# A change to a kernel

A Trainium2 kernel in Tile. Each change is traced through the code before it is run; then its result is given, and at the end why.

## The inputs

From the reference program:

~~~python
D_MODEL = 1024
BATCH = 1
SEQ = 1024
DEPTH = 1
MLA_HEADS = 8
QK_NOPE = 64
QK_ROPE = 32
V_HEAD = 64
Q_LORA = 256
KV_LORA = 128
ROPE_THETA = 10000.0
Q_BLOCK = 128
MLA_WIDTH = MLA_HEADS * V_HEAD
RWKV_HEADS = 8
RWKV_HEAD = 64
RWKV_WIDTH = RWKV_HEADS * RWKV_HEAD
DECAY_LORA = 64
A_LORA = 64
GATE_LORA = 128
GN_EPS = 64e-5
N_BRANCHES = 2
MIX_WIDTH = MLA_WIDTH + RWKV_WIDTH
FFN_HIDDEN = 2816
CONV_WIDTH = 3
NORM_EPS = 1e-6
MLA_COLS = Q_LORA + KV_LORA + QK_ROPE
RWKV_COLS = 3 * RWKV_WIDTH + A_LORA + 2 * DECAY_LORA + 2 * GATE_LORA
GATE_COLS = N_BRANCHES * D_MODEL
IN_COLS = MLA_COLS + RWKV_COLS + GATE_COLS
N_MIXERS = 4
D_FF = 4 * D_MODEL
RMS_EPS = 1e-6
CONV_KERNEL = 31
SHORT_CONV = 3
FOX_HEADS = 16
FOX_HEAD_DIM = D_MODEL // FOX_HEADS
GLA_HEADS = 4
GLA_DK = D_MODEL // 2
GLA_DV = D_MODEL
GLA_DK_HEAD = GLA_DK // GLA_HEADS
GLA_DV_HEAD = GLA_DV // GLA_HEADS
GLA_GATE_RANK = 16
GLA_TAU = 16.0
GLA_CHUNK = 64
_drawn_inputs = setup_inputs
def setup_inputs(seed=0):
    out = dict(first_inputs(seed))
    for name, value in second_inputs(seed + 1).items():
        if name != "x":
            out[name + "_2"] = value
    return out
def setup_inputs(seed=0):
    import zlib
    import numpy as np
    out = dict(_drawn_inputs(seed))
    spreads = {}
    factors = {'b_gate': 3.178,
     'q_a_norm_g': 8.0,
     'kv_a_norm_g': 8.0,
     'qn_norm_g': 8.0,
     'qr_norm_g': 8.0,
     'kn_norm_g': 8.0,
     'kr_norm_g': 8.0,
     'w2': 64.0,
     'a0': 14.144,
     'ln_x_b': 30.069,
     'ffn_conv_b': 19.98,
     'a_b_in_2': 67.212,
     'a_conv_b_2': 59.531,
     'a_ln_b_2': 86.914,
     'a_b_out_2': 60.801,
     'a2': 3.703,
     'k_k': 24.317,
     'k_a': 8.0,
     'r_k': 4.833,
     'ln_x_g': 8.0,
     'norm_ffn_g': 5.502,
     'mix_norm_2': 26.4,
     'mlp_norm_2': 3.738,
     'a_ln_g_2': 32.294}
    for name, (base, spread) in spreads.items():
        noise = np.random.default_rng([zlib.crc32(name.encode()), seed]).standard_normal(out[name].shape)
        drawn = base * np.exp(spread * noise) if base else spread * noise
        out[name] = __import__('jax').numpy.asarray(drawn.astype(out[name].dtype))
    for name, factor in factors.items():
        out[name] = (out[name] * factor).astype(out[name].dtype)
    return out
~~~

## The kernel

This version passes the check below. Parts that the changes do not touch are left out, as marked.

~~~python
import math
from contextlib import contextmanager
from itertools import zip_longest
import numpy as np
import concourse.bass as bass
import concourse.tile as tile
from concourse import mybir
F32 = mybir.dt.float32
F32R = mybir.dt.float32r
BF16 = mybir.dt.bfloat16
I32 = mybir.dt.int32
AF = mybir.ActivationFunctionType
# ... lines 13 to 17 left out
D = 1024
NF = 22
NM = 32
# ... lines 21 to 28 left out
PAR = {}
_n = 0
for _name, _w in [
    ("g_mix", 8), ("g_ffn", 8), ("g_mix2", 8), ("g_mlp", 8), ("b_gate", 16), ("q_a", 2), ("kv_a", 1),
    ("qn", 1), ("kn", 1), ("mup", 16), ("mun", 16), ("a0", 4), ("k_k", 4), ("k_a", 4), ("r_k", 4),
    ("fw", 66), ("fb", 22), ("ab_in", 16), ("cw", 248), ("cb", 8), ("al_g", 8), ("al_b", 8),
# ... lines 35 to 38 left out
CON = {"ident": 0, "trif": 128, "trib": 256, "maskf": 384, "maskb": 512, "bones": 640, "invf": 768, "rev": 784}
NCON = 912
BRO = {"qr": (0, 32), "kr": (32, 32), "lng": (64, 512), "lnb": (576, 512)}
# ... lines 42 to 44 left out
class Builder:
# ... lines 46 to 49 left out
    def pool(self, name, bufs=1, space=None):
        kw = {"name": name, "bufs": bufs, "reuse_waits": "tile"}
        if space is not None:
# ... lines 53 to 56 left out
    def par(self, name, i=0, p0=0, p1=128):
        o, _ = PAR[name]
        return self.par_t[p0:p1, o + i:o + i + 1]
    def con(self, name, w=128):
        o = CON[name]
        return self.con_t[:, o:o + w]
    def act(self, out, in_, func=AF.Copy, scale=1.0, bias=None, accum=None):
        kw = {}
        if bias is not None:
            kw["bias"] = bias
# ... lines 67 to 83 stand in the diff
        nc = self.nc
        eng = nc.gpsimd if pool else nc.vector
        eng.tensor_tensor(out=out, in0=src, in1=hi.bitcast(F32), op=ALU.subtract)
    def weight(self, src, w=1024, pool=False):
        nc = self.nc
        raw = self.wraw.tile([128, 1024], F32, name="raw", tag="raw")
        nc.sync.dma_start(out=raw[:, :w], in_=src)
# ... lines 91 to 94 left out
    def mm3(self, ps, lh, ll, rh, rl, first, last):
        mm = self.nc.tensor.matmul
        mm(ps, lh, rh, start=first, stop=False)
        mm(ps, lh, rl, start=False, stop=False)
        mm(ps, ll, rh, start=False, stop=last)
    def lin_cm(self, ps, hl, acts, half, k0=0, w0=0):
# ... lines 101 to 105 left out
    def lin_tm(self, ps, hls, acts, i, c0, w):
        n = len(acts)
        half, j = divmod(i, 4)
# ... lines 109 to 114 left out
    def split(self, src, act, g=None, pool=False):
        nc = self.nc
        if g is None:
            self.act(act[:, 0, :], src)
            self.low(act[:, 1, :], src, act[:, 0, :], pool)
        else:
            self.act(act[:, 0, :], src, scale=g)
            nc.vector.scalar_tensor_tensor(out=act[:, 1, :], in0=src, scalar=g, in1=act[:, 0, :].bitcast(F32),
                                           op0=ALU.mult, op1=ALU.subtract)
    def rsqrt(self, tp, v, scale, eps, shape, tag, eng=None, op=ALU.add):
        eng = eng or self.nc.vector
        a, b, r = [tp.tile(shape, F32, name=tag + n, tag=tag + n, bufs=2) for n in "abr"]
        eng.tensor_scalar(out=a, in0=v, scalar1=scale, scalar2=eps, op0=ALU.mult, op1=op)
        i = lambda t: t.bitcast(I32)
        eng.tensor_scalar(out=i(r), in0=i(a), scalar1=-0.5, scalar2=float(0x5F375A86), op0=ALU.mult, op1=ALU.add)
        for _ in range(3):
            eng.tensor_tensor(out=b, in0=r, in1=r, op=ALU.mult)
            eng.tensor_tensor(out=b, in0=b, in1=a, op=ALU.mult)
            eng.tensor_scalar(out=b, in0=b, scalar1=-0.5, scalar2=1.5, op0=ALU.mult, op1=ALU.add)
            eng.tensor_tensor(out=r, in0=r, in1=b, op=ALU.mult)
        return r
    def norm(self, xs, gname, actp, tmp, tag="act", bufs=4):
        nc = self.nc
        acts = [[None, None] for _ in range(8)]
        for half in range(2):
            xn = []
            for j in range(4):
                x = xs(4 * half + j) if callable(xs) else xs[4 * half + j]
                junk = tmp.tile([128, 1024], BF16, name="junk", tag="junk", bufs=1)
                ss = tmp.tile([128, 1], F32, name="ss", tag="ss", bufs=4)
                self.act(junk, x, AF.Square, accum=ss)
                r = self.rsqrt(tmp, ss, 1.0 / D, 1e-6, [128, 1], "nr")
                t = tmp.tile([128, 1056], F32, name="t4", tag="t4", bufs=bufs)[:, :1024]
                nc.vector.tensor_scalar(out=t, in0=x, scalar1=r, scalar2=None, op0=ALU.mult)
                xn.append(t)
            for k in range(8):
                ps = self.ps.tile([128, 512], F32, name="ps", tag="ps")
                for j in range(4):
                    nc.tensor.transpose(ps[:, j * 128:(j + 1) * 128], xn[j][:, k * 128:(k + 1) * 128], self.ident)
                a = actp.tile([128, 2, 512], F32R, name="act", tag=tag)
                self.split(ps, a, self.par(gname, k))
                acts[k][half] = a
        return acts
    def phase_in(self):
        nc, d = self.nc, self.d
        with self.pool("inact", 16) as actp, self.pool("intmp") as tmp, \
# ... lines 161 to 163 left out
            o, _ = PAR["mup"]
            nc.vector.tensor_tensor(out=al, in0=self.par_t[:, o:o + 16], in1=self.par_t[:, o + 16:o + 32], op=ALU.add)
            nc.vector.tensor_scalar(out=al, in0=al, scalar1=-1.0, scalar2=1.0, op0=ALU.mult, op1=ALU.add)
            self.alo = tmp.tile([128, 1024], F32, name="alo")
            with self.pool("whl", 4) as self.whl, self.pool("prep") as tp:
                self.t4 = lambda: tp.tile([128, 1056], F32, name="t4", tag="t4", bufs=6)
                big = []
                def xs(i):
                    if i % 3 == 0:
                        big.append(tp.tile([128, 3072], F32, name="xl", tag="qk", bufs=2))
# ... lines 174 to 178 left out
                for _ in self.in_first(tp):
                    next(work, None)
                for _ in work:
                    pass
            with self.pool("whl", 3) as self.whl, self.pool("strm") as tp:
                self.t4 = lambda: tp.tile([128, 1056], F32, name="t4", tag="t4", bufs=9)
                self.in_streams(tp)
    def in_tile(self, m):
        nc = self.nc
        hl = self.weight(self.d["w_r"][m])
        cp = self.t4()
        nc.gpsimd.memset(cp[:, 0:1], 0.0)
        nc.gpsimd.memset(cp[:, 1025:1026], 0.0)
        for half in range(2):
            ps = self.ps.tile([128, 512], F32, name="ps", tag="ps")
            self.lin_cm(ps, hl, self.acts, half)
            self.act(cp[:, 1 + 512 * half:513 + 512 * half], ps)
        u = self.t4()[:, :1024]
        nc.vector.tensor_scalar(out=u, in0=cp[:, 1:1025], scalar1=self.al[:, m:m + 1], scalar2=None, op0=ALU.mult)
        nc.vector.scalar_tensor_tensor(out=u, in0=cp[:, 0:1024], scalar=self.par("mup", m), in1=u,
                                       op0=ALU.mult, op1=ALU.add)
        nc.vector.scalar_tensor_tensor(out=u, in0=cp[:, 2:1026], scalar=self.par("mun", m), in1=u,
                                       op0=ALU.mult, op1=ALU.add)
# ... lines 202 to 204 left out
    def in_first(self, tp):
        nc, d = self.nc, self.d
        bank = self.bank
        for dr in range(2):
# ... lines 209 to 216 left out
            tri = self.con("trib" if dr else "trif")
            for i in range(8):
# ... lines 219 to 222 left out
                self.act(sg, ps, AF.Sigmoid)
# ... lines 224 to 230 left out
        for dr in range(2):
            u = self.in_tile(14 + dr)
            self.act(u, u, AF.Sigmoid)
# ... lines 234 to 238 left out
    def in_gate(self, m):
        hl = self.weight(self.d["w_g"][m])
        g = self.t4()[:, :1024]
        for half in range(2):
            ps = self.ps.tile([128, 512], F32, name="ps", tag="ps")
            self.lin_cm(ps, hl, self.acts, half)
            self.act(g[:, half * 512:half * 512 + 512], ps, AF.Sigmoid, bias=self.par("b_gate", m))
        self.nc.sync.dma_start(out=self.gates[m], in_=g)
    def in_streams(self, tp):
        rk = self.in_rk(0)
        m = 8
        for p in range(4):
# ... lines 251 to 258 left out
            for _ in range((1, 1, 2, 4)[p]):
# ... lines 260 to 264 left out
    def in_keys(self, tp, p, r, k):
# ... lines 266 to 268 left out
        sel = self.con("bones")[:, 0:128:64]
        hs = lambda t, j: t[:, j * 512:j * 512 + 512]
        t4 = lambda: self.t4()[:, :1024]
        a2 = tp.tile([128, 128], F32, name="a2", tag="a2", bufs=1)
        nc.sync.dma_start(out=a2[64:128], in_=d["a2"][:, p * 128:p * 128 + 128])
        A = t4()
        for j in range(2):
            ps = bank()
            nc.tensor.matmul(ps, a2[64:128], hs(self.alo, j)[64:128], start=True, stop=True)
            self.act(hs(A, j), ps, AF.Sigmoid, bias=self.par("a0", p))
        kk = t4()
        self.act(kk, k, AF.Square, scale=self.par("k_k", p))
        ps = bank()
        for i in range(8):
            nc.tensor.matmul(ps[:, 2 * i:2 * i + 2], kk[:, i * 128:(i + 1) * 128], sel, start=True, stop=True)
        rs = self.rsqrt(tp, ps[:, 0:16], 1.0, 1e-24, [128, 16], "kr", op=ALU.max)
        for j in range(2):
            ps = bank(4, 128)
            for i in range(4):
                for h in range(2):
                    c = 8 * j + 2 * i + h
                    nc.tensor.matmul(ps[h * 64:h * 64 + 64, i], bc(rs[:, c:c + 1], [128, 64]), self.ident, start=True, stop=True)
            stt(out=hs(kk, j), in0=hs(k, j), scalar=self.par("k_k", p), in1=ps.rearrange("p i t -> p (i t)"),
                op0=ALU.mult, op1=ALU.mult)
        km = t4()
        ts(out=km, in0=A, scalar1=1.0, scalar2=self.par("k_a", p), op0=ALU.subtract, op1=ALU.mult)
        stt(out=km, in0=km, scalar=1.0, in1=k, op0=ALU.add, op1=ALU.mult)
        tt(out=A, in0=kk, in1=A, op=ALU.mult)
        rk = k
        stt(out=rk, in0=r, scalar=self.par("r_k", p), in1=km, op0=ALU.mult, op1=ALU.mult)
        ps = bank()
# ... lines 300 to 303 left out
    def in_pair(self, tp, p, r, kk, bv, km):
# ... lines 305 to 308 left out
        for dr in range(2):
            step = -1 if dr else 1
            aa = tp.tile([128, 16, 64], F32, name="aa", tag="aa", bufs=2)
            for c0 in (0, 8):
                ch = lambda t: t[:, c0 * 64:c0 * 64 + 512].rearrange("p (c t) -> p c t", t=64)
                rows = slice(15 - c0, None if c0 else 7, -1) if dr else slice(c0, c0 + 8)
# ... lines 315 to 391 left out
    def in_merge(self, tp, p):
        nc = self.nc
        dx, dxt = self.dinv[p % 2, 0], self.dinv[p % 2, 1]
        for dr in range(2):
# ... lines 396 to 398 left out
            w1 = tp.tile([128, 16, 32], F32, name="w1", tag="w1")
# ... lines 400 to 424 left out
        for half in range(2):
# ... lines 426 to 478 left out
    def mla_prep(self, tp, cm, half):
# ... lines 480 to 486 left out
        for j, (a, n) in enumerate(parts):
            ss = tp.tile([128, 4], F32, name="ss3", tag="ss3", bufs=2)
# ... lines 489 to 492 left out
            rs = self.rsqrt(tp, ss, 1.0 / n, 1e-6, [128, 4], "cr")
            tt(out=cm[:, :, a:a + n], in0=cm[:, :, a:a + n], in1=bc(rs[:, :, None], [128, 4, n]), op=ALU.mult)
        kr = cm[:, :, 384:416]
        o, _ = BRO["kr"]
# ... lines 497 to 499 left out
        acts = []
# ... lines 501 to 532 left out
        rs = self.rsqrt(tp, qss, 1.0, 1e-6, [128, 4, 8, 3], "qr")
        o, _ = BRO["qr"]
# ... lines 535 to 545 left out
        for h in range(8):
            for j, (t, g) in enumerate(((q, gq), (k, self.par("kn")))):
                ps = pp.tile([128, 512], F32, name="ms", tag="ms")
                for i in range(4):
                    nc.tensor.transpose(ps[0:96, i * 128:(i + 1) * 128], t[:, i, h, :], self.ident)
# ... lines 551 to 555 left out
    def attn_setup(self, ap, heads):
        nc = self.nc
        self.qk = []
        for j in range(min(heads, 2)):
# ... lines 560 to 563 left out
            self.qk.append((qT, kT))
    def attn_load(self, h, ap):
        nc = self.nc
        raw = lambda: ap.tile([128, 512], F32, name="lq", tag="lq", bufs=2)
        for j, t in enumerate(self.qk[h % 2]):
# ... lines 569 to 580 left out
    def attn_sums(self, h, ap, pp):
# ... lines 582 to 586 left out
        for i in range(8):
            qq = slice(i * 128, i * 128 + 128)
            for c in range(2):
# ... lines 590 to 593 left out
                self.act(ps, ps, AF.Exp, bias=nm[:, i, c:c + 1], accum=es[:, i, c:c + 1])
# ... lines 595 to 602 left out
        tt(out=sm, in0=w[:, :, 0], in1=w[:, :, 1], op=ALU.add)
        self.act(sm, sm, AF.Ln)
        tt(out=sm, in0=mn, in1=sm, op=ALU.subtract)
        ps = pp.tile([128, 512], F32, name="as", tag="as", bufs=NAS)
        nc.tensor.transpose(ps[0:8, 0:128], sm, self.ident)
# ... lines 608 to 612 left out
    def attn_out(self, h, v, ap, pp):
# ... lines 614 to 616 left out
        for half in range(2):
# ... lines 618 to 634 left out
            tt(out=ob, in0=acc[0:64, :], in1=ob, op=ALU.add)
            nc.sync.dma_start(out=self.oab[h * 64:h * 64 + 64, c], in_=ob)
    def phase_rwkv(self, units=8, heads=8):
        nc = self.nc
        with self.pool("rw") as rp, self.pool("rt") as tp, self.pool("rps", 1, PSUM) as self.rpp, \
# ... lines 640 to 648 left out
            for g in range(9):
# ... lines 650 to 654 left out
                if g < heads:
                    v[g] = self.attn_load(g, ap)
                    both.append(self.attn_sums(g, ap, pp))
                if 0 < g <= heads:
                    both.append(self.attn_out(g - 1, v[g - 1], ap, pp))
                for _ in zip_longest(*both):
                    pass
    def rw_prep(self, g, rp, tp):
# ... lines 663 to 667 left out
        def load(t, src, q=slice(None)):
            nc.sync.dma_start(out=t[q].rearrange("k d q s t -> k (d q) (s t)"),
                              in_=src[:, :, q, 2 * g:2 * g + 2].rearrange("d q k s t -> k (d q) (s t)"))
# ... lines 671 to 673 left out
        load(bk, self.bkd)
        for h in range(2):
            load(lh[h], self.lhd, hb(h))
# ... lines 677 to 679 left out
        load(tb, self.tbd)
        for i in range(2):
            for dr in range(2):
                mask = self.con("maskb" if dr else "maskf")
# ... lines 684 to 690 left out
            for h in range(2):
                ps = bank(2, 4, 64)
                q = hb(h)
                for dr in range(2):
                    for p in range(4):
                        nc.tensor.transpose(ps[:, dr, p], bk[q, dr, p, i, :], self.ident[q, q])
                self.act(bkt[h][:, i], ps)
        return Z, lh, ab, bkt, tb
    def rw_scan(self, g, tp, Z, lh, ab, bkt, tb):
# ... lines 700 to 711 left out
        for i in range(2):
# ... lines 713 to 727 left out
            if g < 7 or i == 0:
# ... lines 729 to 731 left out
                tt(out=zt, in0=px, in1=zs, op=ALU.add)
# ... lines 733 to 743 left out
    def rw_out(self, od, tiles, g, tp, bank):
# ... lines 745 to 747 left out
        sm = tp.tile([128, 2, 8], F32, name="gs", tag="gs", bufs=2)
        va = tp.tile([128, 2, 8], F32, name="va", tag="va", bufs=2)
        for dr in range(2):
            nc.vector.tensor_reduce(out=sm[:, dr], in_=od[dr], axis=AX.X, op=ALU.add)
# ... lines 752 to 754 left out
            self.act(s2, od[dr], AF.Square)
            nc.vector.tensor_reduce(out=va[:, dr], in_=s2, axis=AX.X, op=ALU.add)
        rs = self.rsqrt(tp, va, 1.0 / 64, 64e-5, [128, 2, 8], "gr", pool)
        for dr in range(2):
            rows = slice(tiles[dr] * 128, tiles[dr] * 128 + 128)
            tt(out=od[dr], in0=od[dr], in1=bc(rs[:, dr, :, None], [128, 8, 64]), op=ALU.mult)
            y = od[dr].rearrange("p h e -> p (h e)")
            o, _ = BRO["lng"]
            tt(out=y, in0=y, in1=self.bro[:, o:o + 512], op=ALU.mult)
            vn = tp.tile([128, 8, 64], F32, name="vn", tag="vn")
            nc.sync.dma_start(out=vn.rearrange("p h e -> p (h e)"), in_=self.vt[rows, :])
            pool.tensor_tensor(out=vn, in0=vn, in1=bc(self.bon[:, tiles[dr], :, None], [128, 8, 64]), op=ALU.mult)
            o, _ = BRO["lnb"]
            tt(out=y, in0=y, in1=self.bro[:, o:o + 512], op=ALU.add)
            tt(out=od[dr], in0=od[dr], in1=vn, op=ALU.add)
            gl = tp.tile([128, 128], F32, name="gl", tag="gl")
            nc.sync.dma_start(out=gl, in_=self.dglo[dr][:, rows])
# ... lines 772 to 774 left out
            if g < 4:
                nc.sync.dma_start(out=self.obt[rows, :], in_=y)
                continue
            ot = tp.tile([128, 512], F32, name="ot", tag="vn")
            nc.sync.dma_start(out=ot, in_=self.obt[rows, :])
            pool.tensor_tensor(out=y, in0=y, in1=ot, op=ALU.add)
            po = bank(4, 128)
            for p in range(4):
                nc.tensor.transpose(po[:, p], y[:, p * 128:p * 128 + 128], self.ident)
            ob = tp.tile([128, 4, 128], F32, name="obs", tag="s2")
# ... lines 785 to 795 stand in the diff
        return self.banks.tile([128, 512], F32, name="ps", tag="ps", bufs=8)
# ... lines 797 to 802 stand in the diff
        out = []
        for o in (0, 512):
            hl = self.pair(own)
            self.act(hl[:, 0, :], raw[:, o:o + 512])
            self.low(hl[:, 1, :], raw[:, o:o + 512], hl[:, 0, :], pool)
            out.append(hl)
        return out
    def cols(self, ps, w, acts, k0=0):
        n = len(acts)
        for k in range(n):
            q, o = divmod(k0 + k, 4)
            h, a, c = w[q], acts[k], slice(o * 128, o * 128 + 128)
            self.mm3(ps, h[:, 0, c], h[:, 1, c], a[:, 0, :], a[:, 1, :], k == 0, k == n - 1)
    def rows(self, ps, ws, acts, j, n):
        t = slice(j * 128, j * 128 + 128)
        for k, (a, w) in enumerate(zip(acts, ws)):
# ... lines 819 to 832 stand in the diff
            for j in range(4):
                nc.tensor.transpose(ps[:, j * 128:(j + 1) * 128], xn[j][:, k * 128:(k + 1) * 128], self.ident)
            a = self.pair()
            self.split(ps, a, self.par(gname, k))
            acts.append(a)
        return acts
    def add_rows(self, i, n, ps):
        r = self.R[i][:, n * 512:n * 512 + 512]
        self.nc.vector.tensor_tensor(out=r, in0=ps, in1=r, op=ALU.add)
    def mix(self, half):
        nc, d = self.nc, self.d
        tt = nc.vector.tensor_tensor
        hc = slice(half * 512, half * 512 + 512)
        for i in range(4 * half, 4 * half + 4):
            nc.sync.dma_start(out=self.R[i], in_=d["x"][i * 128:(i + 1) * 128, :])
        oa = []
        for k in range(8):
            src = self.oab if k < 4 else self.obb
            t = self.half_tile()
            nc.sync.dma_start(out=t, in_=src[(k % 4) * 128:(k % 4) * 128 + 128, hc])
            a = self.pair(True)
            self.split(t, a)
            oa.append(a)
        gm = []
        for m in range(8):
            w = self.weight1(d["w_o"][m])
            y = []
            for b in range(2):
                g = self.half_tile()
                nc.sync.dma_start(out=g, in_=self.gates[b * 8 + m][:, hc])
                ps = self.bank2()
                self.cols(ps, w, oa[4 * b:4 * b + 4], 4 * b)
                tt(out=g, in0=ps, in1=g, op=ALU.mult)
                y.append(g)
            nc.gpsimd.tensor_tensor(out=y[0], in0=y[0], in1=y[1], op=ALU.add)
            a = self.pair()
            self.split(y[0], a)
            gm.append(a)
        ps = [[self.bank2() for _ in range(2)] for _ in range(4)]
        for k in range(8):
            w, a = self.weight1(d["w_merge"][k]), gm[k]
            for i in range(4):
                t = slice(i * 128, i * 128 + 128)
                for n in range(2):
                    self.mm3(ps[i][n], a[:, 0, t], a[:, 1, t], w[n][:, 0, :], w[n][:, 1, :], k == 0, k == 7)
# ... lines 878 to 893 stand in the diff
        for j in js:
            wg = self.weight1(d["w_gate"][j])
# ... lines 896 to 959 stand in the diff
        dg = []
        for k in range(n):
            if k % 4 == 0:
                dg.append(self.pair(True))
            for b in range(2):
# ... lines 965 to 971 stand in the diff
                g, w = dg[k // 4], slice(k % 4 * 128, k % 4 * 128 + 128)
                self.mm3(acc[h], g[:, 0, w], g[:, 1, w], hs[:, 0, k:k + 512], hs[:, 1, k:k + 512], k == 0, k == n - 1)
    def conf_conv(self, j, hp, acc, halves):
        nc = self.nc
        np, ne = CONV[j]
        w = lambda k: self.par("cw", k * 8 + j)
        o, n = halves[0] * 512, len(halves) * 512
        t = self.cv[j][:, o:o + n]
        for k in range(np):
            x = hp[:, o + k:o + k + n]
            if k == 0:
                self.act(t, x, AF.Identity, scale=w(0), bias=self.par("cb", j))
            else:
                p = self.ph.tile([128, 1024], F32, name="tap", tag="tap", bufs=2)[:, :n]
                self.act(p, x, scale=w(k))
                nc.gpsimd.tensor_tensor(out=t, in0=p, in1=t, op=ALU.add)
        for h in halves:
            a, c = acc[h], slice(h * 512, h * 512 + 512)
            for k in range(np + ne, TAPS):
                x = hp[:, h * 512 + k:h * 512 + k + 512]
                if k == np:
                    nc.vector.tensor_scalar(out=a, in0=x, scalar1=w(k), scalar2=None, op0=ALU.mult)
                else:
                    nc.vector.scalar_tensor_tensor(out=a, in0=x, scalar=w(k), in1=a, op0=ALU.mult, op1=ALU.add)
            t = self.cv[j][:, c]
            nc.vector.tensor_tensor(out=t, in0=a, in1=t, op=ALU.add)
    def conf_mean(self, j, halves):
        for h in halves:
            self.nc.tensor.matmul(self.mean[h], self.ones, self.cv[j][:, h * 512:h * 512 + 512], start=j == 0, stop=j == 7)
    def conf_normed(self, half):
# ... lines 1002 to 1004 left out
        z, zr = self.bank2(), self.bank2()
        for j in range(8):
            t = self.cv[j][:, c]
            tt(out=t, in0=t, in1=self.mean[half], op=ALU.subtract)
            q = self.half_tile()
            self.act(q, t, AF.Square)
            nc.tensor.matmul(z, self.ones, q, start=j == 0, stop=j == 7)
        v = self.half_tile()
        self.act(v, z)
# ... lines 1014 to 1020 stand in the diff
        for j in range(8):
            t = self.cv[j][:, c]
            tt(out=t, in0=t, in1=zr, op=ALU.mult)
            self.act(t, t, AF.Silu, scale=self.par("al_g", j), bias=self.par("al_b", j))
            a = self.pair(True)
# ... lines 1026 to 1040 stand in the diff
        self.split(self.par_t[:, o:o + n], self.cw)
        bo = self.pair(True).bitcast(F32)
        nc.sync.dma_start(out=bo, in_=d["a_bo"].to_broadcast([128, 1024]).rearrange("p (a e) -> p a e", a=2))
        for i in range(8):
            r = self.R[i].rearrange("p (a e) -> p a e", a=2)
# ... lines 1046 to 1057 stand in the diff
            if j < 6:
                self.conf_conv(j, hp, acc, (0, 1))
            else:
                self.conf_conv(j, hp, acc, (0,))
                if j == 7:
                    self.conf_mean(7, (0,))
                    ws = [self.weight2(d["a_out"][k], False, k % 2) for k in range(8)]
                    la = self.conf_normed(0)
# ... lines 1066 to 1072 stand in the diff
    def phase(self, name, raw, whl, nsg, npair):
        self.nsg, self.npair = nsg, npair
        with self.pool(name, 1) as self.ph, self.pool("raw", raw) as self.wraw:
            if whl:
                with self.pool("whl", whl) as self.whl:
                    yield
# ... lines 1079 to 1123 stand in the diff
        b.lhd = dp.tile([2, 4, 128, 16, 128], F32, name="lhd")
        b.bkd = dp.tile([2, 4, 128, 16, 128], F32, name="bkd")
        b.tbd = dp.tile([2, 4, 128, 16, 64], F32, name="tbd")
        b.gates = [dp.tile([128, 1024], F32, name=f"gates{i}") for i in range(16)]
        b.dglo = [dp.tile([128, 1024], F32, name=f"dglo{i}") for i in range(2)]
        b.oab = dp.tile([512, 1024], F32, name="oab")
        b.obb = dp.tile([512, 1024], F32, name="obb")
        b.obt = dp.tile([1024, 512], F32, name="obt")
        b.dmat = dp.tile([2, 128, 32, 32], F32, name="dmat")
        b.doff = dp.tile([2, 2, 2, 32, 16, 32], F32, name="doff")
        b.dinv = dp.tile([2, 2, 128, 32, 32], F32, name="dinv")
# ... lines 1135 to 1140 stand in the diff
            b.pe = ep.tile([128, 2, 16, 4], F32, name="pe")
            b.phase_in()
            b.phase_rwkv()
        with b.pool("res") as res:
            b.R = [res.tile([128, 1024], F32, name=f"R{i}") for i in range(8)]
            b.tail()
def layout(inp):
# ... lines 1148 to 1152 left out
    def rows(w):
        return np.ascontiguousarray(w.reshape(w.shape[0] // 128, 128, w.shape[1]))
    def cols(v):
        return np.ascontiguousarray(v.reshape(-1, 128).T)
# ... lines 1157 to 1163 left out
    par = {n: None for n in PAR}
    for n, src in (("g_mix", "norm_mix_g"), ("g_ffn", "norm_ffn_g"), ("g_mix2", "mix_norm_2"), ("g_mlp", "mlp_norm_2"),
                   ("b_gate", "b_gate"), ("q_a", "q_a_norm_g"), ("kv_a", "kv_a_norm_g"), ("a0", "a0"), ("k_k", "k_k"),
                   ("k_a", "k_a"), ("r_k", "r_k"), ("fb", "ffn_conv_b"), ("ab_in", "a_b_in_2"), ("cb", "a_conv_b_2"),
                   ("al_g", "a_ln_g_2"), ("al_b", "a_ln_b_2")):
        par[n] = cols(L(src))
    one = np.ones(64, np.float32)
    for n, src in (("qn", "qn_norm_g"), ("kn", "kn_norm_g")):
        par[n] = np.concatenate([L(src), one])[:, None]
    mu = rw_order(L("shift_mu"))
    par["mup"], par["mun"] = cols(mu[0]), cols(mu[1])
    par["fw"] = np.concatenate([cols(t) for t in L("ffn_conv_w")], axis=1)
    par["cw"] = np.concatenate([cols(t) for t in L("a_conv_w_2")], axis=1)
    par_a = np.ascontiguousarray(np.concatenate([par[n] for n in PAR], axis=1))
# ... lines 1178 to 1182 left out
    con = np.zeros((128, NCON), np.float32)
    con[:, 0:128] = np.eye(128)
    con[:, 128:256] = np.where(c64 & (s <= t), -EM05, 0.0)
    con[:, 256:384] = np.where(c64 & (s >= t), -EM05, 0.0)
    con[:, 384:512] = np.where(a_cols, s < t, s <= t)
    con[:, 512:640] = np.where(a_cols, s < t, s <= 63 - t)
    con[:, 640:768] = c64
    con[:, 784:912] = c64 & (s + t == 63)
    con[:, 768:784] = (np.float32(10000.0) ** (-np.arange(0, 32, 2, dtype=np.float32) / np.float32(32))).astype(np.float32)
    return {
        "x": np.ascontiguousarray(f("x")[0]),
        "pos": np.ascontiguousarray(f("positions")[0].reshape(8, 128).T),
        "par": par_a,
        "onez": np.concatenate([np.ones((1, 1024), np.float32), np.zeros((63, 1024), np.float32)]),
        "bro": np.ascontiguousarray(bro),
        "con": con,
# ... lines 1199 to 1201 left out
        "w_uq": rows(L("w_uq")),
# ... lines 1203 to 1207 left out
        "w_merge": rows(L("w_merge")),
        "w_gate": cm(L("w_ffn_gate")),
        "w_up": cm(L("w_ffn_up")),
        "w_down": rows(L("w_ffn_down")),
        "a_in": cm(L("a_w_in_2")),
        "a_out": rows(L("a_w_out_2")),
        "a_bo": np.ascontiguousarray(f("a_b_out_2")),
        "w1": cm(L("mlp_w1_2")),
        "w2m": rows(L("mlp_w2_2")),
    }
def kernel(**inputs):
# ... lines 1219 to 1228 left out
    d["out"] = nc.dram_tensor("out_0", (S, D), F32, kind="ExternalOutput").ap()
# ... lines 1230 to 1232 left out
    return np.asarray(r.results[0]["out_0"]).reshape(1, S, D)
~~~

## The check

Each version is built for the chip and then run in the instruction-level simulator with its race detector on. The run must end, and the outputs must be finite and agree with the reference within bounds. A version can fail by a data race, a semaphore race, a deadlock, NaN or inf, wrong values, a read of memory that it has not written, or a refusal by the build. The simulator fills memory that was never written with NaN and refuses most reads of bytes that still belong to an earlier tile. Tile gives a tile its slot at its first write; tiles of one tag take their slots in the order in which the code first writes them, while other ready work may be reordered; a deadlock over slots is found when the kernel is built.

## Change 1, to the kernel above

~~~diff
--- before.py
+++ after.py
@@ -67,17 +67,18 @@
         if accum is not None:
             kw["accum_out"] = accum
         self.nc.scalar.activation(out=out, in_=in_, func=func, scale=scale, **kw)
-    def consts(self):
+    def consts(self, ep):
         nc, d = self.nc, self.d
         cp = self.cp
-        self.con_t = cp.tile([128, NCON], F32, name="con_t")
+        self.con_t = ep.tile([128, NCON], F32, name="con_t")
         nc.sync.dma_start(out=self.con_t, in_=d["con"])
         self.par_t = cp.tile([128, NPAR], F32, name="par_t")
         nc.sync.dma_start(out=self.par_t, in_=d["par"])
         self.eps = cp.tile([128, 2], F32, name="eps")
         nc.vector.memset(self.eps[:, 0:1], 1e-6)
         nc.vector.memset(self.eps[:, 1:2], 64e-5)
-        self.ident = self.con("ident")
+        self.ident = cp.tile([128, 128], F32, name="ident")
+        nc.sync.dma_start(out=self.ident, in_=d["con"][:, 0:128])
         self.ones = cp.tile([128, 128], F32, name="ones")
         nc.vector.memset(self.ones, 1.0 / D)
     def low(self, out, src, hi, pool=False):
@@ -785,11 +786,13 @@
             self.act(ob, po)
             nc.sync.dma_start(out=self.obb[:, rows].rearrange("(q p) t -> p q t", p=128), in_=ob)
     def pair(self, own=False):
+        if own == "cv":
+            return self.ph.tile([128, 2, 512], F32R, name="cv", tag="cv", bufs=8)
         if own:
             return self.ph.tile([128, 2, 512], F32R, name="pair", tag="pair", bufs=self.npair)
         return self.keep.tile([128, 2, 512], F32R, name="act", tag="act", bufs=16)
     def wide_tile(self):
-        return self.keep.tile([128, 1056], F32, name="t4", tag="t4", bufs=4)
+        return self.keep.tile([128, 1056], F32, name="t4", tag="t4", bufs=5)
     def half_tile(self):
         return self.ph.tile([128, 512], F32, name="sg", tag="sg", bufs=self.nsg)
     def bank2(self):
@@ -797,6 +800,8 @@
     def weight1(self, src):
         hl = self.weight(src)
         return [hl[:, :, 0:512], hl[:, :, 512:1024]]
+    def weight_cv(self, src):
+        return self.weight2(src, "cv")
     def weight2(self, src, own=True, pool=False):
         raw = self.wraw.tile([128, 1024], F32, name="raw", tag="raw")
         self.nc.sync.dma_start(out=raw, in_=src)
@@ -819,14 +824,13 @@
             self.mm3(ps, a[:, 0, t], a[:, 1, t], w[n][:, 0, :], w[n][:, 1, :], k == 0, k == len(ws) - 1)
     def normed(self, half, gname):
         nc = self.nc
-        xn = []
-        for j in range(4):
-            x, t = self.R[4 * half + j], self.wide_tile()[:, :1024]
-            ss = self.keep.tile([128, 1], F32, name="ss", tag="ss", bufs=4)
-            self.act(t, x, AF.Square, accum=ss)
-            r = self.rsqrt(self.keep, ss, 1.0 / D, 1e-6, [128, 1], "nr")
-            nc.vector.tensor_scalar(out=t, in0=x, scalar1=r, scalar2=None, op0=ALU.mult)
-            xn.append(t)
+        xn = [self.wide_tile()[:, :1024] for _ in range(4)]
+        ss = self.keep.tile([128, 4], F32, name="ss", tag="ss", bufs=2)
+        for j, t in enumerate(xn):
+            self.act(t, self.R[4 * half + j], AF.Square, accum=ss[:, j:j + 1])
+        r = self.rsqrt(self.keep, ss, 1.0 / D, 1e-6, [128, 4], "nr")
+        for j, t in enumerate(xn):
+            nc.vector.tensor_scalar(out=t, in0=self.R[4 * half + j], scalar1=r[:, j:j + 1], scalar2=None, op0=ALU.mult)
         acts = []
         for k in range(8):
             ps = self.bank2()
@@ -878,16 +882,16 @@
         for i in range(4):
             for n in range(2):
                 self.add_rows(4 * half + i, n, ps[i][n])
-    def down(self, hid, ws, half, last=False):
-        for i in range(4):
+    def down(self, hid, ws, rows, last=False):
+        for r in rows:
+            half, i = divmod(r, 4)
             for n in range(2):
                 ps = self.bank2()
                 self.rows(ps, ws, [h[half] for h in hid], i, n)
-                self.add_rows(4 * half + i, n, ps)
+                self.add_rows(r, n, ps)
             if last:
-                r = 4 * half + i
                 self.nc.sync.dma_start(out=self.d["out"][r * 128:(r + 1) * 128, :], in_=self.R[r])
-    def ffn_block(self, acts, js):
+    def ffn_block(self, acts, js, mid=None):
         nc, d = self.nc, self.d
         tt, ts, stt = nc.vector.tensor_tensor, nc.vector.tensor_scalar, nc.vector.scalar_tensor_tensor
         hid = []
@@ -896,64 +900,83 @@
             cp = self.wide_tile()
             nc.gpsimd.memset(cp[:, 0:1], 0.0)
             nc.gpsimd.memset(cp[:, 1025:1026], 0.0)
+            up = [None, None]
             for half in range(2):
                 ps = self.bank2()
                 self.cols(ps, wg, acts[half])
                 self.act(cp[:, 1 + 512 * half:513 + 512 * half], ps)
+                if mid and not half:
+                    wu = self.weight1(d["w_up"][j])
+                    up[0] = self.bank2()
+                    self.cols(up[0], wu, acts[0])
+                    mid()
             t = self.wide_tile()[:, :1024]
             w = lambda i: self.par("fw", i * NF + j)
             ts(out=t, in0=cp[:, 1:1025], scalar1=w(1), scalar2=self.par("fb", j), op0=ALU.mult, op1=ALU.add)
             stt(out=t, in0=cp[:, 0:1024], scalar=w(0), in1=t, op0=ALU.mult, op1=ALU.add)
             stt(out=t, in0=cp[:, 2:1026], scalar=w(2), in1=t, op0=ALU.mult, op1=ALU.add)
             self.act(t, t, AF.Silu)
-            wu = self.weight1(d["w_up"][j])
+            if not mid:
+                wu = self.weight1(d["w_up"][j])
+            mid = None
             hh = []
             for half in range(2):
                 c = slice(half * 512, half * 512 + 512)
-                ps = self.bank2()
-                self.cols(ps, wu, acts[half])
+                ps = up[half]
+                if ps is None:
+                    ps = self.bank2()
+                    self.cols(ps, wu, acts[half])
                 tt(out=t[:, c], in0=ps, in1=t[:, c], op=ALU.mult)
                 a = self.pair(True)
                 self.split(t[:, c], a)
                 hh.append(a)
             hid.append(hh)
         return hid, [self.weight1(d["w_down"][j]) for j in js]
-    def mlp_block(self, acts, js):
+    def mlp_block(self, acts, js, load, mid=None):
         d = self.d
-        hid = []
-        for j in js:
-            w = self.weight1(d["w1"][j])
-            hh = []
-            for half in range(2):
-                ps = self.bank2()
-                self.cols(ps, w, acts[half])
-                t = self.half_tile()
-                self.act(t, ps, AF.Relu)
-                self.nc.vector.scalar_tensor_tensor(out=t, in0=ps, scalar=0.0, in1=t, op0=ALU.max, op1=ALU.mult)
-                a = self.pair(True)
-                self.split(t, a)
-                hh.append(a)
-            hid.append(hh)
-        return hid, [self.weight1(d["w2m"][j]) for j in js]
-    def conf_gated(self, acts, j, ww=None):
+        hid = [[None, None] for _ in js]
+        ws = {}
+        def up(i, half):
+            if i not in ws:
+                ws[i] = load(d["w1"][js[i]])
+            ps = self.bank2()
+            self.cols(ps, ws[i], acts[half])
+            t = self.half_tile()
+            self.act(t, ps, AF.Relu)
+            self.nc.vector.scalar_tensor_tensor(out=t, in0=ps, scalar=0.0, in1=t, op0=ALU.max, op1=ALU.mult)
+            a = hid[i][half] = self.pair(True)
+            self.split(t, a)
+        if mid:
+            for i in range(len(js)):
+                up(i, 0)
+            mid()
+            for i in range(len(js)):
+                up(i, 1)
+        else:
+            for i in range(len(js)):
+                for half in range(2):
+                    up(i, half)
+        return hid, [load(d["w2m"][j]) for j in js]
+    def conf_gated(self, acts, j, load, mid=None):
         nc, d = self.nc, self.d
         P = TAPS - 1
         hp = self.wide_tile()
         nc.gpsimd.memset(hp[:, 0:P], 0.0)
-        gs = []
-        for b in (1, 0):
-            w = ww[1 - b] if ww else self.weight2(d["a_in"][8 * b + j])
-            for half in range(2):
-                ps = self.bank2()
-                self.cols(ps, w, acts[half])
-                if b:
-                    g = self.half_tile()
-                    self.act(g, ps, AF.Sigmoid, bias=self.par("ab_in", 8 + j))
-                    gs.append(g)
-                else:
-                    o = P + half * 512
-                    nc.vector.scalar_tensor_tensor(out=hp[:, o:o + 512], in0=ps, scalar=self.par("ab_in", j),
-                                                   in1=gs[half], op0=ALU.add, op1=ALU.mult)
+        g, ws = [None, None], [None, None]
+        for b, half in ((1, 0), (0, 0), (1, 1), (0, 1)) if mid else ((1, 0), (1, 1), (0, 0), (0, 1)):
+            if not ws[b]:
+                ws[b] = load(d["a_in"][8 * b + j])
+            if mid and b and half:
+                mid()
+            ps = self.bank2()
+            self.cols(ps, ws[b], acts[half])
+            if b:
+                g[half] = self.half_tile()
+                self.act(g[half], ps, AF.Sigmoid, bias=self.par("ab_in", 8 + j))
+            else:
+                o = P + half * 512
+                nc.vector.scalar_tensor_tensor(out=hp[:, o:o + 512], in0=ps, scalar=self.par("ab_in", j),
+                                               in1=g[half], op0=ALU.add, op1=ALU.mult)
         return hp
     def conf_pe(self, j, hp, acc):
         k0, n = CONV[j]
@@ -965,7 +988,7 @@
                 i = (k0 + k) * 8 + j
                 self.act(dg[-1][:, b, k % 4 * 128:k % 4 * 128 + 128], self.ident, scale=self.cw[:, b, i:i + 1].bitcast(F32))
         for h in range(2):
-            hs = self.keep.tile([128, 2, 528], F32R, name="t4", tag="t4", bufs=4)
+            hs = self.keep.tile([128, 2, 528], F32R, name="t4", tag="t4", bufs=5)
             o = h * 512 + k0
             self.split(hp[:, o:o + 511 + n], hs[:, :, :511 + n])
             for k in range(n):
@@ -1014,7 +1037,7 @@
         pv = self.bank2()
         for i in range(4):
             nc.tensor.matmul(pv[:, i:i + 1], v[:, i * 128:(i + 1) * 128], self.ident[:, 0:1], start=True, stop=True)
-        rs = self.rsqrt(self.keep, pv[:, 0:4], 1.0, 1e-6, [128, 4], "lr")
+        rs = self.rsqrt(self.keep, pv[:, 0:4], 1.0, 1e-6, [128, 4], "nr")
         for i in range(4):
             nc.tensor.transpose(zr[:, i * 128:(i + 1) * 128], bc(rs[:, i:i + 1], [128, 128]), self.ident)
         la = []
@@ -1026,15 +1049,12 @@
             self.split(t, a, pool=j % 3 == 2)
             la.append(a)
         return la
-    def conf_out(self, la, ws, half, between=None):
-        for n in range(2):
-            for i in range(4):
-                ps = self.bank2()
-                self.rows(ps, ws, la, i, n)
-                self.add_rows(4 * half + i, n, ps)
-            if between and not n:
-                between()
-    def conf(self, acts, ww):
+    def conf_out(self, la, ws, half, n):
+        for i in range(4):
+            ps = self.bank2()
+            self.rows(ps, ws, la, i, n)
+            self.add_rows(4 * half + i, n, ps)
+    def conf(self, acts, hp):
         nc, d = self.nc, self.d
         o, n = PAR["cw"]
         self.cw = self.ph.tile([128, 2, n], F32R, name="cw")
@@ -1046,12 +1066,11 @@
             nc.gpsimd.tensor_tensor(out=r, in0=r, in1=bo, op=ALU.add)
         self.mean = [self.bank2() for _ in range(2)]
         self.cv = []
-        hp = self.conf_gated(acts, 0, ww)
         for j in range(8):
-            nxt = self.conf_gated(acts, j + 1) if j < 7 else None
+            nxt = self.conf_gated(acts, j + 1, self.weight2) if j < 7 else None
             if j:
                 self.conf_mean(j - 1, (0, 1))
-            self.cv.append(self.ph.tile([128, 1024], F32, name=f"cv{j}"))
+            self.cv.append(self.ph.tile([128, 1024], F32, name="cv", tag="cv", bufs=8))
             acc = [self.bank2() for _ in range(2)]
             if CONV[j][1]:
                 self.conf_pe(j, hp, acc)
@@ -1066,7 +1085,8 @@
                 self.conf_conv(j, hp, acc, (1,))
             hp = nxt
         self.conf_mean(7, (1,))
-        self.conf_out(la, ws, 0)
+        for n in range(2):
+            self.conf_out(la, ws, 0, n)
         la = self.conf_normed(1)
         return la, ws
     @contextmanager
@@ -1079,45 +1099,54 @@
             else:
                 yield
     def tail(self, phases=("mix", "ffn", "conf", "mlp")):
-        d = self.d
         BL = 3
-        acts = None
-        two = lambda g, f=lambda h: None: [(f(h), self.normed(h, g))[1] for h in range(2)]
+        acts = [None, None]
+        def second(gname):
+            def f():
+                acts[1] = self.normed(1, gname)
+            return f
         with self.pool("keep") as self.keep, self.pool("banks", 1, PSUM) as self.banks:
-            if "mix" in phases:
-                with self.phase("mix", 3, 4, 5, 8):
-                    acts = two("g_ffn", self.mix)
-            if "ffn" in phases:
-                acts = acts or two("g_ffn")
-                with self.phase("ffn", 3, 5, 1, 6):
-                    for j0 in range(0, NF, BL):
-                        hid, ws = self.ffn_block(acts, range(j0, min(NF, j0 + BL)))
-                        if j0 + BL < NF:
-                            for h in range(2):
-                                self.down(hid, ws, h)
-                        else:
-                            acts = two("g_mix2", lambda h: self.down(hid, ws, h))
-            if "conf" in phases:
-                if "ffn" not in phases:
-                    acts = two("g_mix2")
-                with self.phase("conf", 2, 0, 3, 8):
-                    la, ws = self.conf(acts, None)
-                    self.conf_out(la, ws, 1, lambda: acts.__setitem__(0, self.normed(0, "g_mlp")))
-                acts[1] = self.normed(1, "g_mlp")
-            if "mlp" in phases:
-                if "conf" not in phases:
-                    acts = two("g_mlp")
-                with self.phase("mlp", 3, 5, 3, 6):
-                    for j0 in range(0, NM, BL):
-                        hid, ws = self.mlp_block(acts, range(j0, min(NM, j0 + BL)))
-                        for h in range(2):
-                            self.down(hid, ws, h, j0 + BL >= NM)
+            with self.phase("mix", 3, 4, 4, 8):
+                if "mix" in phases:
+                    self.mix(0)
+                    acts[0] = self.normed(0, "g_ffn")
+                    self.mix(1)
+                elif "ffn" in phases:
+                    acts[0] = self.normed(0, "g_ffn")
+                if "ffn" in phases:
+                    self.down(*self.ffn_block(acts, range(NF % BL), second("g_ffn")), range(8))
+            with self.phase("ffn", 3, 5, 2, 6):
+                if "ffn" in phases:
+                    for j in range(NF % BL, NF, BL):
+                        hid, ws = self.ffn_block(acts, range(j, j + BL))
+                        if j + BL < NF:
+                            self.down(hid, ws, range(8))
+                    self.down(hid, ws, range(6))
+                if "conf" in phases:
+                    acts[0] = self.normed(0, "g_mix2")
+                if "ffn" in phases:
+                    self.down(hid, ws, range(6, 8))
+                if "conf" in phases:
+                    hp = self.conf_gated(acts, 0, self.weight1, second("g_mix2"))
+            with self.phase("conf", 2, 0, 3, 8):
+                if "conf" in phases:
+                    la, ws = self.conf(acts, hp)
+                    self.conf_out(la, ws, 1, 0)
+                if "mlp" in phases:
+                    acts[0] = self.normed(0, "g_mlp")
+                if "conf" in phases:
+                    self.conf_out(la, ws, 1, 1)
+                if "mlp" in phases:
+                    self.down(*self.mlp_block(acts, range(NM % BL), self.weight_cv, second("g_mlp")), range(8))
+            with self.phase("mlp", 3, 5, 3, 6):
+                if "mlp" in phases:
+                    for j in range(NM % BL, NM, BL):
+                        self.down(*self.mlp_block(acts, range(j, j + BL), self.weight1), range(8), j + BL == NM)
 INS = ["x", "onez", "pos", "par", "bro", "con", "w_mla", "w_r", "w_g", "w_uq", "w_ukv", "w2", "a2", "g2", "w_o", "w_merge",
        "w_gate", "w_up", "w_down", "a_in", "a_out", "a_bo", "w1", "w2m"]
 def body(tc, d):
     b = Builder(tc, d)
     with b.pool("cp") as b.cp, b.pool("dr", 1, DRAM) as dp:
-        b.consts()
         b.dec = [dp.tile([4, 128, 1024], F32, name=f"dec{i}") for i in range(2)]
         b.vt = dp.tile([1024, 512], F32, name="vt")
         b.vz = dp.tile([16, 2, 64, 2, 4, 64], F32, name="vz")
@@ -1135,6 +1164,7 @@
         b.qkd = dp.tile([2, 8, 96, 1024], F32, name="qkd")
         b.vd = dp.tile([1024, 512], F32, name="vd")
         with b.pool("early") as ep:
+            b.consts(ep)
             b.bro = ep.tile([128, NBRO], F32, name="bro")
             tc.nc.sync.dma_start(out=b.bro, in_=d["bro"].to_broadcast([128, NBRO]))
             b.bon = ep.tile([128, 8, 8], F32, name="bon")
~~~

### Trace

1. The hunks in order.
- `consts(ep)`: `con_t` goes to pool "early". `ident` becomes its own [128,128] tile in `cp`, loaded by DMA.
- `pair("cv")` is new: tag "cv", 8 slots in `ph`. Tag "t4" in `keep` goes from 4 to 5 slots.
- `weight_cv` is new.
- `normed` uses one `ss` [128,4] and one `rsqrt` of shape [128,4].
- `down` takes a row list.
- `ffn_block`, `mlp_block` and `conf_gated` get `mid`, and the last two get `load`.
- `conf_pe` takes `bufs=5`. `conf_normed` renames "lr" to "nr".
- `conf_out` does one n per call. `conf` receives `hp`, and the cv tiles share tag "cv".
- `tail` is rescheduled: mix gets nsg 4, ffn gets nsg 2. `b.consts(ep)` moves inside "early".

2. Does anything read `con_t` after "early" closes? In the printed tail code, `conf_pe`, `conf_normed` and `normed` use only `self.ident`, `self.ones` and `self.par`. All three live in `cp`. The uses of `con("bones")`, `con("trib")` and `con("maskb")` are in `phase_in` and `phase_rwkv`, both inside `with b.pool("early")`. `ident` is filled from `d["con"][:, 0:128]`, which `layout` sets to `np.eye(128)`. `consts` runs before `phase_in`. Creating `cp` tiles while a later pool is open has a counterpart: `keep` tiles are created inside a phase pool.

3. Space in the conf phase, in bytes per partition.
- `res` holds 8 x 4096 = 32768.
- `keep`: act 16 x 4096 = 65536, t4 5 x 4224 = 21120, ss 2 x 32 = 64, nr 3 tags x 2 x 32 = 192. Sum 86912.
- conf: pair 8 x 4096 = 32768, cv 32768, sg 3 x 2048 = 6144, cw 2 x 248 x 4 = 1984, tap 2 x 4096 = 8192. Sum 81856. raw adds 2 x 4096 = 8192.
- `cp`: the printed PAR widths sum to 477, so 1908, padded to 1920. eps 32, ident 512, ones 512. Sum 2976.
- Total 32768 + 86912 + 81856 + 8192 + 2976 = 212704.

The Trainium skill's SBUF page gives 224 KiB less 16 KiB, about 208 KiB; take about 212,800. That leaves very little, about 100 bytes. The version before comes to 211872 by the same sum (t4 16896, con_t 3648, ss 128, nr and lr 192 each). The fit is tight but holds on the printed tiles. Lines 35 to 38 and 1002 to 1004 are left out.

4. The other phases. mix: 32768 + 4 x 2048 + 3 x 4096 + 4 x 8192 = 86016, below conf's 90048. ffn: 24576 + 4096 + 12288 + 40960 = 81920. mlp: 83968. The early phases grow by only 512 bytes, and their total cannot be formed from the printed lines.

5. `normed`. Four t4 tiles are first written by the Square activations in order. Each writes its own column through `accum=ss[:, j:j + 1]`, so all of `ss` is written before `rsqrt` reads it. `r[:, j:j + 1]` is a [128,1] scalar. In `keep`, "nr" has shape [128,4] in both users. No column is left unwritten.

6. `ffn_block` with `mid`, in the mix phase. `range(NF % BL)` = range(1), so j = 0. Slots of t4: `cp` holds one, and `normed` needs four at once, which makes five of five. `cp` is released only after half 1, which needs `acts[1]`. Could this lock? The four xn tiles get the four remaining slots and the transposes release them, then `t` takes one. With `bufs=5` it closes.

7. Banks during that `mid`. The first `ps` is evacuated, `up[0]` holds one bank, and `normed` takes eight in turn, then half 1 takes one more. If slots went strictly round, the tile eight after `up[0]` would wait for it for ever. Slots come from a free pool, however: `self.mean` stays in two banks across the whole convolution while many other "ps" tiles pass. So seven banks remain to cycle.

8. Values in the same block. `up[0]` uses `wu` and `acts[0]`; half 1 computes its own product with `acts[1]`, which `second` stores into the list passed as `acts`. `mid = None` follows, and every j has a defined `wu`. whl use is wg, wu and w_down: three of four. Act slots: `gm` of `mix(1)` 8 plus `acts[0]` 8 = 16; `gm` is finished before `mid` needs eight. In `mix`, live `half_tile`s are the two in `y`, so nsg 4 is enough.

9. The ffn phase. j = 1, 4, ..., 19 covers 1 to 21. The last trip fails `22 < 22`, so its `down` is split into `range(6)` and `range(6, 8)`. `normed(0)` reads rows 0 to 3, already final. `second("g_mix2")` runs after rows 6 and 7 are added. hid takes 6 of 6 pairs. whl: three w_down plus two a_in loads make five.

10. `conf_gated` with `mid`. The order is (1,0), (0,0), mid, (1,1), (0,1). hp plus four xn is five t4 slots. `g[0]` is read before `g[1]` is needed, so nsg 2 suffices. `hp` lies in `keep` and survives the phase change. All eight transpose groups of `normed` precede the next `ps`, and no bank is held here. Without `mid` the order equals the old loop, and `load` returns two [128,2,512] parts either way.

11. Conf end. `ws` fills 16 act slots. `conf_out(la, ws, 1, 0)` releases the eight `ws[k][0]`, which `normed(0, "g_mlp")` takes. Both n of half 0 were added before, so R[0..3] are final. `conf_out(la, ws, 1, 1)` then frees the rest for `second("g_mlp")`. R[4..7] are final by then.

12. The "cv" tag. Eight cv tiles of 4096 bytes are live until `conf_normed(1)` reads them last. `range(NM % BL)` = range(2) loads two w1 and two w2m, each two pairs: eight tiles, all first written later in code order. Even without early release of w1 they fit. F32R tiles are also 4096 bytes. hid takes four pairs after `la` is consumed. No user waits on a later one.

13. The mlp phase. j = 2, 5, ..., 29; only j = 29 gives `last`, so each output row is stored once after both n. `up` with three j and two halves fills 6 pairs, and whl goes as before. Operand placement is unchanged: one PSUM tensor input per VectorE instruction, and gpsimd stays on SBUF.

14. Weighing. No value, order or slot fault was found. The riskiest new access is the reuse of "cv" slots by `weight_cv`, closed by the last read in `conf_normed(1)` before `mlp_block`. The closest limit is the space left in step 3, about 100 bytes, where a refusal for space remains the main alternative. The forecast is a pass.

Verdict before the run: it passes the check (chance of passing: 82 in 100).

### Result

The version passed the check.

## Why change 1 passed

A near version deadlocked:

~~~text
DeadlockException: Deadlock detected!
Tile t4_12733 (needed by I-12738, InstActivation from kernel.py::69) is waiting for a slot of tag 't4' (without tag= or offset=, a tile's tag is its name) of pool 'keep' (bufs=4); all of that tag's slots are held by t4_12671, t4_12730, t4_12731, t4_12732.
If the tiles on a line above must be live at the same time, raise bufs= for their tag or give some of them another tag.
  line 1259, in kernel: with tile.TileContext(nc, schedule_with_timeline_sim=True) as tc:
~~~

From that version to this one (the hunks that bear on the fault; 6 others are left out):

~~~diff
--- before.py
+++ after.py
@@ -792,5 +793,5 @@
         return self.keep.tile([128, 2, 512], F32R, name="act", tag="act", bufs=16)
     def wide_tile(self):
-        return self.keep.tile([128, 1056], F32, name="t4", tag="t4", bufs=4)
+        return self.keep.tile([128, 1056], F32, name="t4", tag="t4", bufs=5)
     def half_tile(self):
         return self.ph.tile([128, 512], F32, name="sg", tag="sg", bufs=self.nsg)
@@ -988,5 +989,5 @@
                 self.act(dg[-1][:, b, k % 4 * 128:k % 4 * 128 + 128], self.ident, scale=self.cw[:, b, i:i + 1].bitcast(F32))
         for h in range(2):
-            hs = self.keep.tile([128, 2, 528], F32R, name="t4", tag="t4", bufs=4)
+            hs = self.keep.tile([128, 2, 528], F32R, name="t4", tag="t4", bufs=5)
             o = h * 512 + k0
             self.split(hp[:, o:o + 511 + n], hs[:, :, :511 + n])
~~~

The likeliest break was the count of live "t4" tiles where `mid` puts `normed` inside a block. In `ffn_block`, `cp = self.wide_tile()` is written for half 0 by `self.act(cp[:, 1 + 512 * half:513 + 512 * half], ps)`. Then `mid()` runs `normed(1, ...)`, which makes four `wide_tile()` tiles. `cp` cannot be released, because half 1 still writes it and needs `acts[1]`, which that `normed` produces. The first transpose group, over `for j in range(4)`, reads all four xn tiles. So five must be live, and `bufs=5` in `wide_tile` (repeated in `conf_pe`) gives them. `conf_gated` has the same shape: `hp` plus four.

The near version had four slots. Its message says a "t4" tile needed by an activation at `kernel.py::69`, the helper `act`, waits while four others hold every slot; the holders are one older tile and three consecutive ones. That is likely `cp` and the first three xn tiles, with the fourth Square waiting. The message does not say which block it was.

Change 1 also frees bytes (`con_t` into "early", "lr" to "nr", mix `nsg` 5 to 4), likely to pay for the fifth slot; whether these are among the six hunks left out between the two versions is not shown. The rule comes from the code and the message.

On a chip. No chip run of this version is shown, and a pass in the simulator leaves that open.

The trace in hindsight. The forecast was right. Step 6 decided it: `cp` plus four xn tiles fill "five of five", and step 10 repeats the count for `hp`. The near version's message confirms that four slots lock.

Step 3 recounts: 32768 + 86912 + 81856 + 8192 + 2976 = 212704, about 100 bytes under the limit of about 208 KiB. It rested partly on left-out PAR lines; the pass settles that the phase fits, not the exact margin. Step 4 left the early total open, and the build settles that too. Step 7 leaned on a free-pool reading of slots, and the pass is consistent with it.

To carry over. When a callback that allocates several tiles of a tag is moved between the first write and the last use of another tile of that tag, add that held tile to the callback's simultaneous tiles and compare the sum with `bufs`.
